# A change to a kernel

A Trainium2 kernel in raw Bass. Each change is traced through the code before it is run; then its result is given, and at the end why.

## The inputs

From the reference program:

~~~python
D_MODEL = 2048
BATCH = 1
SEQ = 512
DEPTH = 2
ROPE_THETA = 10000.0
ROPE_DIM = 64
Q_BLOCK = 128
NORM_EPS = 1e-6
NEG_INF = -1e30
DA_HEADS = 4
DA_QK_DIM = 64
DA_V_DIM = 128
DA_WIDTH = DA_HEADS * DA_V_DIM
DA_SUBLN_EPS = 1e-5
SW_HEADS = 16
SW_KV_HEADS = 2
SW_HEAD_DIM = 64
SW_WINDOW = 128
SW_WIDTH = SW_HEADS * SW_HEAD_DIM
SW_KV_WIDTH = SW_KV_HEADS * SW_HEAD_DIM
MLA_HEADS = 4
MLA_NOPE_DIM = 128
MLA_ROPE_DIM = 64
MLA_V_DIM = 128
MLA_Q_RANK = 512
MLA_KV_RANK = 512
MLA_WIDTH = MLA_HEADS * MLA_V_DIM
D_MIX = DA_WIDTH + SW_WIDTH + MLA_WIDTH
IN_SPLITS = (
    2 * DA_HEADS * DA_QK_DIM, 2 * DA_HEADS * DA_QK_DIM, DA_WIDTH, DA_WIDTH,
    SW_WIDTH, SW_KV_WIDTH, SW_KV_WIDTH, SW_WIDTH,
    MLA_Q_RANK, MLA_KV_RANK, MLA_ROPE_DIM, MLA_WIDTH,
)
D_IN = 5952
DEPTH_2 = 1
D_MIX_2 = D_MODEL
POOL_WIDTH = D_MIX_2 // 2
SSM_WIDTH = D_MIX_2 - POOL_WIDTH
POOL_WINDOWS = (2, 4, 8, 16)
N_POOL_GROUPS = len(POOL_WINDOWS)
POOL_GROUP = POOL_WIDTH // N_POOL_GROUPS
def setup_inputs(seed=0):
    out = dict(first_inputs(seed))
    for name, value in second_inputs(seed + 1).items():
        if name != "x":
            out[name + "_2"] = value
    return out
def setup_inputs(seed=0):
    import zlib
    import numpy as np
    out = dict(_drawn_inputs(seed))
    spreads = {}
    factors = {'diff_subln_w': 2.817,
     'sink_logits': 4.522,
     'mla_q_norm_w': 8.0,
     'mla_kv_norm_w': 8.0,
     'norm_gain_2': 8.0,
     'pool_scale_2': 23.295,
     'a_re_2': 64.0,
     'a_im_2': 62.968,
     'log_dt_2': 64.0,
     'b_re_2': 64.0,
     'b_im_2': 64.0,
     'c_re_2': 64.0,
     'c_im_2': 64.0,
     'final_gain_2': 7.711,
     'p_2': 8.0,
     'w_ple_2': 8.0,
     'w_ple_gate_2': 8.0}
    for name, (base, spread) in spreads.items():
        noise = np.random.default_rng([zlib.crc32(name.encode()), seed]).standard_normal(out[name].shape)
        drawn = base * np.exp(spread * noise) if base else spread * noise
        out[name] = __import__('jax').numpy.asarray(drawn.astype(out[name].dtype))
    for name, factor in factors.items():
        out[name] = (out[name] * factor).astype(out[name].dtype)
    return out
~~~

## The kernel

This version passes the check below. Parts that the changes do not touch are left out, as marked.

~~~python
from contextlib import ExitStack
import numpy as np
import concourse.bass as bass
from concourse import mybir
F32 = mybir.dt.float32
F32R = mybir.dt.float32r
BF16 = mybir.dt.bfloat16
I32 = mybir.dt.int32
ALU = mybir.AluOpType
ACT = mybir.ActivationFunctionType
AX = mybir.AxisListType.X
P = 128
T = 512
TT = T // P
D = 2048
KT = D // P
LAYERS = 2
# ... lines 18 to 33 left out
PARAM_LAYOUT = [("pre", 32), ("post", 32), ("sub", 2), ("qn", 8), ("kvn", 8), ("gain2", 16), ("pscale", 8),
# ... lines 35 to 118 left out
        self.eng, self.sem, self.n, self.i, self.per = eng, sem, 0, None, 0
    def link(self, ins):
        ins.then_inc(self.sem, 1)
        self.n += 1
        self.eng.wait_ge(self.sem, self.n if self.i is None else self.i * self.per + self.n)
# ... lines 124 to 134 left out
def build_program(nc, x, positions, w_in, w_uq, w_ukv, w_out, p_2, w_in_2, w_pool_2, w_glu_2, w_out_2, w_ple_2,
                  w_ple_gate_2, params, ssm_params, consts, out):
    at, UNITS, ROUNDS = plan_units()
    with ExitStack() as ctx:
        def sb(name, shape, dt=F32):
            return ctx.enter_context(nc.sbuf_tensor(name, shape, dt))
        def sem(name):
            return ctx.enter_context(nc.semaphore(name))
# ... lines 143 to 146 left out
        tiles = sb("tiles", [P, KT, T])
# ... lines 148 to 156 left out
        sin_t = sb("sin_t", [P, T])
        rstd = sb("rstd", [P, T])
        cst = sb("cst", [P, CONST["end"]])
        ones = sb("ones", [P, P])
# ... lines 161 to 165 left out
        ident, perm = cst[:, 0:128], cst[:, 452:580]
# ... lines 167 to 173 left out
        gate = att[:, 6144:7168].rearrange("p (f n) -> p f n", f=2)
        tanh_g = att[:, 7168:8192].rearrange("p (f n) -> p f n", f=2)
        sq = att[:, 8192:9216].rearrange("p (f n) -> p f n", f=2)
        rstd_lat = sq[:, 1]
# ... lines 178 to 185 stand in the diff
        def C(name, i=0, n=None):
            o, w = c_at[name]
            return col[:, o + i:o + i + (n or 1)]
        b_st = att[:, 0:2048].rearrange("p (k r n) -> p k r n", k=8, r=2)
        c_st = att[:, 2048:4096].rearrange("p (k r n) -> p k r n", k=8, r=2)
        cs_sn = [(att[:, 4096:4608], att[:, 4608:5120]), (cos_t[:], sin_t[:])]
# ... lines 192 to 201 left out
        tanh_s = [cos_t, sin_t]
# ... lines 203 to 222 left out
        gemm_ps = ctx.enter_context(nc.psum_tensor("gemm_ps", [P, 2, T], F32))
        s_ps = ctx.enter_context(nc.psum_tensor("s_ps", [P, 2, T], F32))
        to_ps = ctx.enter_context(nc.psum_tensor("to_ps", [P, 4, T], F32))
        t_ps, o_ps = to_ps[:, 0:2], to_ps[:, 2:4]
        a_scores = [s_ps[:, :, :], to_ps[:, 1:3]]
        x_dram = nc.dram_tensor("x_scratch", [P, KT, T], F32).ap()
        gate_dram = nc.dram_tensor("gate_scratch", [P, KT, T], F32).ap()
        ple_dram = nc.dram_tensor("ple_scratch", [P, LAYERS, 2, 2, T], F32).ap()
# ... lines 231 to 238 left out
        ready = sem("ready")
        dve_own, act_own = sem("dve_own"), sem("act_own")
        hi_done, act_ready = sem("hi_done"), sem("act_ready")
# ... lines 242 to 247 stand in the diff
        rot_in = [sem(f"rot_in{b}") for b in range(4)]
        gate_tanh, gate_done, gate_out = sem("gate_tanh"), sem("gate_done"), sem("gate_out")
        gates_in, x_back, x_out = sem("gates_in"), sem("x_back"), [sem(f"x_out{c}") for c in range(3)]
# ... lines 251 to 276 left out
        fin_gained, pool_scaled = sem("fin_gained"), sem("pool_scaled")
        fin_in, fin_scaled, fin_out = sem("fin_in"), sem("fin_scaled"), sem("fin_out")
        NORMS = {}
# ... lines 280 to 283 left out
        NORMS = {k: i for i, k in enumerate(order)}
# ... lines 285 to 288 left out
        SSQ = {"x0": 1, "cq0": 2, "ckv0": 3, "post0": 4, "x1": 5, "cq1": 6, "ckv1": 7, "post1": 8, "x2": 9, "fin": 10}
# ... lines 290 to 293 left out
        SCALE = {"A": 64 ** -0.5, "B": 64 ** -0.5, "C": 192 ** -0.5}
# ... lines 295 to 313 left out
        POOL_LAST = (2, 3, 0, 1)
        for l in range(LAYERS):
            for key, t0 in (("bg1", 8), ("bg0", 4), ("cg", 12), ("ag", 0)):
                for r in range(2):
# ... lines 318 to 323 stand in the diff
            def slot_free(u):
                sp.wait_ge(wlo_done, u + 1)
            def load(u, slot, dst, src, inc=32):
                sp.dma_start(dst, src).then_inc(raw_in[slot], inc)
# ... lines 328 to 333 left out
            def wide_cols(key, w, col0, pairs, after=0):
                u0 = at[key][0] + 4 * after
                with sp.Fori(0, pairs) as i:
# ... lines 337 to 339 left out
            def rotate(l, br, views, first=0):
                for k, (t, sems) in enumerate(views, first):
                    n = l * ROPE_N + ROPES[br] + k
                    for s, v in sems:
                        sp.wait_ge(s, v)
                    if n >= 4:
                        sp.wait_ge(roped, n - 3)
                    for p in range(0, P, 32):
                        sp.dma_start(rot[n % 4][p:p + 32], t[p ^ 32:(p ^ 32) + 32]).then_inc(rot_in[n % 4], 16)
            for l in range(LAYERS):
# ... lines 350 to 372 left out
                if l:
                    sp.wait_ge(ssq_out, SSQ[f"x{l}"])
                rotate(l, "C", [(tiles[:, 9], [(bank_taken[0], at[("uq", l)][1] + 4)]),
                                (tiles[:, 10], [(bank_taken[1], at[("uq", l)][1] + 4)]),
                                (tiles[:, 8], [(bank_taken[1], at[("ckr", l)][1] + 2)])])
# ... lines 378 to 391 left out
                for n in range(8):
                    slot_free(u0 + n)
                    load(None, n % 4, wide_slot(w_raw, n % 4), w[:, 2 * n:2 * n + 2, A_V:A_V + 512])
                    if n in (4, 7):
                        sp.wait_ge(p_tp, l * ATT_ITEMS + 16)
# ... lines 397 to 462 left out
            sp.wait_ge(ahead_out, 32 * LAYERS)
            for f in range(2):
                sp.wait_ge(bank_taken[f], at[("wo2", 0)][1] + 9)
            for l in range(LAYERS):
                for c in range(2):
                    for f in range(2):
# ... lines 469 to 483 stand in the diff
        @block.gpsimd
        def _(pool):
            pool.nop().then_inc(wlo_done, RING)
            with pool.Fori(0, UNITS // RING) as i:
                for s in range(RING):
                    for half in range(2):
                        k = slice(2 * half, 2 * half + 2)
# ... lines 491 to 499 stand in the diff
            split_to = [0]
            def split_one(u, slot, turn):
                act.wait_ge(raw_in[slot], turn * 32 + 32)
                act.wait_ge(mm_done, u * 2 + 2)
                for k in range(0, UK, 2):
                    act.copy(w_hi[:, slot, k:k + 2], w_raw[:, slot, k:k + 2]).then_inc(whi_done, 1)
# ... lines 506 to 522 left out
            def warm(norm):
                act.wait_ge(eps_set, 1)
                act.activation(C("warm", NORMS[norm]), C("eps"), ACT.Sqrt)
            def root(norm, warmed=False):
                i, to = NORMS[norm], rstd_lat if norm[0] == "c" else rstd[:]
                if not warmed:
                    warm(norm)
# ... lines 530 to 535 stand in the diff
                act.wait_ge(bank_taken[f], gate_rounds[n] + 2)
                if n:
                    act.wait_ge(gate_done, 2 * n)
                act.activation(tanh_g[:, f], gate[:, f], ACT.Tanh, scale=0.5).then_inc(gate_tanh, 1)
# ... lines 540 to 542 left out
            def exp_step(l, br, m):
# ... lines 544 to 549 left out
                if br == "B":
                    w0 = 0 if qb else 128
                    for j in range(4):
                        v = prob[n % 3][:, j * 256 + w0:(j + 1) * 256]
                        act.activation(v, v, ACT.Exp, bias=sm[:, 4 + j:5 + j], scale=SCALE[br],
                                       accum_out=sm[:, 8 + j:9 + j])
                    act.activation(sm[:, 12:16], sm[:, 16:20], ACT.Exp).then_inc(exped, 1)
                else:
                    nk = (qb + 1) * 128
                    for c in range(2 if br == "A" else 1):
                        src = s_ps[:, n % 2, 0:nk] if br == "C" else a_scores[n % 2][:, c, 0:nk]
                        last = act.activation(prob[n % 3][:, c * 512:c * 512 + nk], src, ACT.Exp,
                                              bias=sm[:, 4 + c:5 + c], scale=SCALE[br],
                                              accum_out=sm[:, 8 + c:9 + c])
                    last.then_inc(exped, 1)
            def pt_step(l, br, m):
# ... lines 566 to 570 left out
                if br == "B":
                    v = t_ps[:, :, :].rearrange("p a (s k q) -> p (a s) k q", s=2, k=2)
                    o = prob_t[:, b, :].rearrange("p (a k q) -> p a k q", a=4, k=2)
                    if qb:
                        act.copy(prob_t[:, b, :], t_ps[:, :, :].rearrange("p a n -> p (a n)")).then_inc(p_copied, 1)
                    else:
                        act.copy(o[:, :, 1], v[:, :, 1]).then_inc(p_copied, 1)
                else:
                    nk = (qb + 1) * 128
                    act.copy(prob_t[:, b, 0:nk], t_ps[:, 0, 0:nk]).then_inc(p_copied, 1)
            def split_y(l, i):
# ... lines 582 to 587 left out
                act.activation(act_hi[:, i], tiles[:, kt], ACT.Copy, scale=0.5).then_inc(hi_done, 1)
            def qk_split(l, i):
# ... lines 590 to 592 left out
                act.copy(qk_high(ROPE_A[i]), tiles[:, ROPE_A[i]]).then_inc(qk_hi, 1)
# ... lines 594 to 659 left out
            for l in range(LAYERS):
                through(("ckv", l), 4)
                root(f"cq{l}")
                for kt in range(4):
# ... lines 664 to 666 left out
                    act.copy(sub_hi[:, kt], tiles[:, 4 + kt]).then_inc(lat_hi, 1)
                through(("uq", l), 4)
                if l == 0:
# ... lines 670 to 673 left out
                    act.activation(C("elam", 0, 4), o_ps[:, 1, 0:4], ACT.Exp).then_inc(lam_exp, 1)
                through(("bg1", l), 2)
                root(f"ckv{l}")
                for kt in range(4):
                    act.wait_ge(lat_in, 8 * l + 4 + kt + 1)
                    act.wait_ge(mm_done, unit_end(("uq", l), 4))
                    act.copy(sub_hi[:, kt], tiles[:, kt]).then_inc(lat_hi, 1)
# ... lines 681 to 701 left out
                act.activation(att[:, 2048:4096], att[:, 2048:4096], ACT.Sqrt).then_inc(sub_sqrt, 1)
# ... lines 703 to 716 left out
                if l == LAYERS - 1:
                    act.wait_ge(roped, LAYERS * ROPE_N)
                    act.dma_start(sin_t[:, 0:POLE_COLS], ssm_params[:, 0:POLE_COLS]).then_inc(poles_in, 16)
# ... lines 720 to 725 left out
                    act.activation(half_sin, ang, ACT.Sin, scale=0.5)
# ... lines 727 to 729 left out
                for i in range(4):
                    act.copy(sub_hi[:, i], gates_b[:, 4 + i]).then_inc(ahead_hi, 1)
                through(("wo", l), 31)
                warm(f"post{l}")
                for f in range(2):
                    act.wait_ge(mm_done, unit_end(("wo", l), 31) + f + 1)
# ... lines 736 to 742 stand in the diff
                        act.copy(gates_b[:, 2 + 4 * f:4 + 4 * f, 256 * c:256 * c + 256],
                                 (s_ps, t_ps)[c][:, f, :].rearrange("p (k n) -> p k n", k=2)).then_inc(ahead_taken, 1)
                ahead_take(0)
                through(("wo", l), 32)
                for kt in range(KT):
# ... lines 748 to 753 left out
                    act.wait_ge(xnew, KT * l + kt + 1)
                    act.wait_ge(mm_done, unit_end(("wo", l), 32))
                    act.activation(act_hi[:, kt], tiles[:, kt], ACT.Copy,
                                   scale=C("pre", 16 + kt) if l == 0 else C("gain2", kt)).then_inc(hi_done, 1)
# ... lines 758 to 763 left out
                if l == LAYERS - 1:
# ... lines 765 to 773 left out
            def turns(n):
# ... lines 775 to 779 left out
                for h in range(2):
                    mark = own.mark(act.activation(s[:, h * CHUNKS:(h + 1) * CHUNKS], chunk_no, ACT.Identity,
                                                   bias=C("magic", 0), scale=scol[:, 1, 2 * n + h:2 * n + h + 1]))
                own.wait(mark)
                act.activation(s, s, ACT.Identity, bias=C("magic", 1)).then_inc(turns_done, 1)
            def trig(n):
# ... lines 786 to 789 left out
                act.activation(c, c, ACT.Sin, bias=C("half_pi"), scale=-TWO_PI_SAFE).then_inc(trig_done, 1)
            def gelu_square(k):
                act.wait_ge(gelu_y, k + 1)
                own.link(act.activation(o_ps[:, k % 2], tiles[:, 8 + k], ACT.Square))
                act.activation(o_ps[:, k % 2], o_ps[:, k % 2], ACT.Identity, bias=C("gelu_1"),
                               scale=0.044715).then_inc(gelu_sq, 1)
            def gelu(k):
                act.wait_ge(gelu_in, k + 1)
                act.activation(o_ps[:, k % 2], o_ps[:, k % 2], ACT.Tanh, scale=0.7978845608028654).then_inc(gelu_tanh, 1)
            def gates_out(r):
                act.wait_ge(ssm_tp, 4)
                if r:
                    act.wait_ge(gate_out, 16 * (SPILLED * LAYERS + r))
                for f in range(2):
                    act.wait_ge(mm_done, unit_end(("sg", 0), 4 * r + 3) + f + 1)
                    act.copy(gate_raw[:, f], gemm_ps[:, f, :]).then_inc(bank_taken[f], 1)
                for f in range(2):
                    act.wait_ge(bank_taken[f], at[("sg", 0)][1] + r + 2)
                act.wait_ge(gates_in, 16 * LAYERS)
# ... lines 809 to 847 left out
            def pool_split_hi(r):
                for k in range(2):
# ... lines 850 to 852 left out
                    act.copy(sub_hi[:, 2 * (r % 2) + k], tiles[:, 2 * GROUPS[r] + k]).then_inc(pool_hi, 1)
# ... lines 854 to 856 left out
            act.wait_ge(ahead_out, 32 * LAYERS)
# ... lines 858 to 870 left out
            for k in range(8):
                act.activation(act_hi[:, k], tiles[:, 8 + k], ACT.Copy, scale=0.5).then_inc(hi_done, 1)
# ... lines 873 to 880 left out
            def split_y2(kt):
                if kt == 0:
                    act.wait_ge(y_ready, LAYERS * Y_GATED + 1)
                if kt == 8:
                    act.wait_ge(y_ready, LAYERS * Y_GATED + 2)
                    act.wait_ge(mm_done, unit_end(("glu", 0), 20))
                act.activation(act_hi[:, (kt + 8) % 16], tiles[:, kt], ACT.Copy,
                               scale=0.5 if kt < 8 else 0.25).then_inc(hi_done, 1)
            for r in range(8):
                last = glu_unit(r, 1)
                through(("glu", 0), last)
                act.wait_ge(mm_done, unit_end(("glu", 0), last) + 1)
# ... lines 893 to 896 left out
                act.activation(tanh2, gemm_ps[:, 0, :], ACT.Tanh, scale=0.5).then_inc(bank_taken[0], 1)
# ... lines 898 to 904 left out
            for kt in range(8, KT):
# ... lines 906 to 910 left out
            for k in range(2):
                act.copy(sub_hi[:, k], p_feat[:, k]).then_inc(pt_hi, 1)
            through(("wo2", 0), 34)
            act.wait_ge(mm_done, unit_end(("wo2", 0), 34))
            for kt in range(KT):
                act.wait_ge(bank_taken[kt % 2], at[("wo2", 0)][1] + kt // 2 + 2)
                act.copy(act_hi[:, kt], tiles[:, kt]).then_inc(hi_done, 1)
# ... lines 918 to 921 left out
            with act.Fori(0, 7) as i:
                u0, r0 = at[("pleg", 0)]
                for s in range(RING - 1):
                    split_one(i * RING + (u0 + RING + s), s, i + (u0 + RING) // RING)
                for f in range(2):
                    if f:
                        split_one(i * RING + (u0 + 2 * RING - 1), RING - 1, i + (u0 + RING) // RING)
# ... lines 929 to 947 stand in the diff
            tt, ts, stt = dve.tensor_tensor, dve.tensor_scalar, dve.scalar_tensor_tensor
            def round_done(key, last_unit, f):
                dve.wait_ge(mm_done, last_unit * 2 + (2 * RING + 2 * at[key][0] + f + 1))
            def take(f, dst, scale=rstd, ps=gemm_ps):
                if scale is None:
                    dve.tensor_copy(dst, gemm_ps[:, f, :]).then_inc(bank_taken[f], 1)
                else:
                    tt(dst, ps[:, f, :], scale[:], ALU.mult).then_inc(bank_taken[f], 1)
            def lo_part(version, kt, scale, place=None):
                slot = kt if place is None else place
                dve.wait_ge(hi_done, VERS[version] + slot + 1)
                if scale is None:
                    ins = tt(act_lo[:, slot], tiles[:, kt], act_hi[:, slot].bitcast(F32), ALU.subtract)
                else:
                    ins = stt(act_lo[:, slot], tiles[:, kt], scale, act_hi[:, slot].bitcast(F32), ALU.mult, ALU.subtract)
                ins.then_inc(act_ready, 1)
            def square_sum(first):
                for kt in range(4):
# ... lines 966 to 968 left out
                    else:
# ... lines 970 to 973 left out
                        else:
                            ins.then_inc(ssq_in, 1)
            def rms(norm, dst=None):
                to = rstd_lat if norm[0] == "c" else rstd[:]
# ... lines 978 to 983 stand in the diff
                own.wait(mark)
            def latent(l, which, first, gain):
                n0 = 8 * l + 4 * which
                for kt in range(5):
                    if kt < 4:
                        stt(tiles[:, first + kt], tiles[:, first + kt], C(gain, 4 * l + kt), rstd_lat,
# ... lines 990 to 1004 left out
            def gate_end(n):
                for f in range(2):
                    dve.wait_ge(gate_tanh, 2 * n + f + 1)
                    stt(gate[:, f], tanh_g[:, f], 1.0, gate[:, f], ALU.add, ALU.mult).then_inc(gate_done, 1)
# ... lines 1009 to 1032 left out
            def max_step(l, br, m):
# ... lines 1034 to 1039 left out
                if br == "B":
                    w0 = 0 if qb else 128
                    dve.wait_ge(p_tp, n - 2)
                    for j in range(4):
                        last = dve.tensor_tensor_reduce(prob[n % 3][:, 256 * j + w0:256 * j + 256],
                                                        s_ps[:, j // 2, j % 2 * 256 + w0:j % 2 * 256 + 256],
                                                        band[:, w0:256], 1.0, -3e38, ALU.add, ALU.max, sm[:, j:j + 1])
                    last.then_inc(shifted, 1)
                    dve.wait_ge(shifted, l * 16 + m + 1)
                    sink, neg_sink = (C(k, 16 * l + 4 * h, 4).rearrange("p (s a) -> p a s", s=2)
# ... lines 1050 to 1200 left out
            for l in range(LAYERS):
# ... lines 1202 to 1220 left out
                        dve.tensor_copy(C("rcol", 0, 4), t_ps[:, 0, :].rearrange("p (t n) -> p t n", t=4)[:, :, 0])\
# ... lines 1222 to 1238 left out
                rope(l, "C", [tiles[:, 9]])
# ... lines 1240 to 1246 left out
                        rope(l, "C", [tiles[:, 10], tiles[:, 8]], 1)
# ... lines 1248 to 1261 left out
                        ins = ts(tiles[:, 8 + 2 * b + t], (s_ps, o_ps)[b][:, t, :], C("rcol", 2 * b + t), None, ALU.mult)
# ... lines 1263 to 1290 left out
                for f, dst in enumerate((k_b, v_feat)):
                    round_done(("bkv", l), 3, f)
                    tt(dst, o_ps[:, f, :], rstd[:], ALU.mult).then_inc(kv_taken, 1)
# ... lines 1294 to 1302 left out
                dve.tensor_copy(v_b, o_ps[:, 0, :].rearrange("p (t n) -> p t n", t=4)).then_inc(v_in, 1)
# ... lines 1304 to 1316 left out
                for first, count in ((0, 2), (2, 2), (4, 3)):
                    with dve.Fori(0, count) as i:
# ... lines 1319 to 1326 left out
                    own.leave(count)
# ... lines 1328 to 1332 left out
                    if l == LAYERS - 1 and first == 0:
                        pole_angles()
                    elif l == LAYERS - 1 and first == 2:
                        pole_inputs()
                dve.nop().then_inc(ssq_in, 1)
# ... lines 1338 to 1344 stand in the diff
                    if kt < KT:
                        if kt >= 14:
                            dve.wait_ge(bank_taken[kt % 2], at[("wo", l)][1] + 9)
                        if kt:
                            dve.wait_ge(xnew, KT * l + kt)
                        own.link(tt(o_ps[:, 1, :], tiles[:, kt], o_ps[:, 0, :], ALU.mult))
                        stt(tiles[:, kt], o_ps[:, 1, :], C("post", 16 * l + kt), wide[:, kt],
                            ALU.mult, ALU.add).then_inc(xnew, 1)
                    if 1 <= kt <= KT:
                        dve.wait_ge(xnew, KT * l + kt)
                        lo_part(f"x{l + 1}", kt - 1, pre[kt - 1])
                    if 10 <= kt < 16:
                        dve.wait_ge(sq_done, KT * (l + 1) + kt - 1)
# ... lines 1358 to 1364 left out
                dve.wait_ge(sq_done, KT * (l + 2))
                own.link(tt(wide[:, 14], wide[:, 14], wide[:, 15], ALU.add))
                dve.nop().then_inc(ssq_in, 1)
            rms(f"x{LAYERS}")
# ... lines 1369 to 1372 left out
            for s in x_out[:2]:
                dve.wait_ge(s, 16 * LAYERS)
# ... lines 1375 to 1399 left out
            dve.wait_ge(x_out[2], 16 * LAYERS)
# ... lines 1401 to 1603 left out
            for r in range(8):
# ... lines 1605 to 1607 left out
                stt(tiles[:, 8 + r], tanh2, 1.0, gemm_ps[:, 1, :], ALU.add, ALU.mult).then_inc(bank_taken[1], 1)
# ... lines 1609 to 1622 left out
                if r == 2:
                    dve.wait_ge(wp_taken, 8)
                    dve.nop().then_inc(y_ready, 1)
# ... lines 1626 to 1630 left out
            dve.wait_ge(x_back, 16 * (LAYERS + 1))
# ... lines 1632 to 1636 left out
            def ple_take(r):
# ... lines 1638 to 1640 left out
                dve.tensor_copy(wide[:, 2 * r:2 * r + 2], (s_ps, o_ps)[r % 2][:, :, :]).then_inc(ple_taken, 1)
# ... lines 1642 to 1654 left out
            dve.wait_ge(ahead_back, 16 * 4 * LAYERS)
            own.link(dve.memset(cos_t[:], 0.0))
            for f in range(2):
                dve.nop().then_inc(pleg_tanh, 1)
            with dve.Fori(0, 7) as i:
                own.enter(i, 6)
                for f in range(2):
# ... lines 1662 to 1664 left out
                    stt(w, sq[:, f], 1.0, w, ALU.add, ALU.mult).then_inc(pleg_tanh, 1)
                    dve.wait_ge(pleg_tanh, i * 2 + (f + 3))
                    own.link(stt(t, w, 0.5, t, ALU.mult, ALU.add))
                    own.link(tt(sin_t[:], t, t, ALU.mult))
                    own.link(tt(cos_t[:], cos_t[:], sin_t[:], ALU.add))
            own.leave(7)
            dve.nop().then_inc(ssq_in, 1)
            for f in range(2):
                w, t = wide[:, 14 + f], tiles[:, 14 + f]
                dve.wait_ge(bank_taken[f], 7 + (at[("pleg", 0)][1] + 2))
# ... lines 1675 to 1686 stand in the diff
            sub_op = (sub_hi, sub_lo)
            def product(ps, left_hi, left_lo, right_hi, right_lo, first, last):
                pe.matmul(ps, left_hi, right_hi, start=first, stop=False, skip_group_check=True)
                pe.matmul(ps, left_hi, right_lo, start=False, stop=False, skip_group_check=True)
                return pe.matmul(ps, left_lo, right_hi, start=False, stop=last, skip_group_check=True)
            def unit(u, slot, rnd, banks, op, k0, nk, first, last, ps=gemm_ps, ready=None):
                pe.wait_ge(wlo_done, u + (RING + 1))
                for f, jobs in enumerate(banks):
# ... lines 1695 to 1698 left out
                    for n, job in enumerate(jobs):
                        for k in range(nk):
                            st, en = first and k == 0, last and k == nk - 1
# ... lines 1702 to 1704 left out
                            if job[0] == "f":
                                mm = product(ps[:, f, :], job[1](w_hi[:, slot, k]), job[1](w_lo[:, slot, k]),
                                             a_hi, a_lo, st, en)
                            else:
                                _, t, c, w, o = job
                                mm = product(gemm_ps[:, f, o:o + w], a_hi[:, t * 128:(t + 1) * 128],
                                             a_lo[:, t * 128:(t + 1) * 128], w_hi[:, slot, k, c:c + w],
                                             w_lo[:, slot, k, c:c + w], st and n == 0, en)
                    if len(banks) == 1:
                        mm.then_inc(mm_done, 2)
                    elif jobs:
                        mm.then_inc(mm_done, 1)
# ... lines 1717 to 1719 left out
            def tokens_unit(u, slot, op, k0, first, last):
                pe.wait_ge(wlo_done, u + (RING + 1))
                hi, lo = wide_slot(w_hi, slot), wide_slot(w_lo, slot)
                for t in range(TT):
                    for k in range(2):
                        a_hi, a_lo = (v[:, k0 + k, t * 128:(t + 1) * 128] for v in op)
                        mm = product((s_ps, o_ps)[t // 2][:, t % 2, :], a_hi, a_lo, hi[:, k], lo[:, k],
                                     first and k == 0, last and k == 1)
                    if t % 2:
                        mm.then_inc(mm_done, 1)
# ... lines 1730 to 1741 left out
            def ones_product(norm, squares=(sq[:, 0],), lasts=None):
                pe.wait_ge(ssq_in, SSQ[norm])
                for i, s in enumerate(squares):
                    if i and lasts is not None:
# ... lines 1746 to 1759 stand in the diff
                for k in range(2):
                    mm = product((s_ps, t_ps)[c][:, f, :], sub_hi[:, 2 + k, cut], sub_lo[:, 2 + k, cut], sub_hi[:, k],
                                 sub_lo[:, k], k == 0, k == 1)
                mm.then_inc(ahead_mm, 1)
            def first_pairs(key, version, layers_done):
                u0, r0 = at[key]
                for j in range(4):
# ... lines 1767 to 1771 left out
                    for k in range(UK):
                        first, last, kt = j == 0 and k == 0, j == 3 and k == 3, 4 * j + k
                        pe.wait_ge(hi_done, VERS[version] + kt + 1)
                        for p, f, w in groups:
                            ps, slot = (gemm_ps, s_ps)[p][:, f, :], (2 * j + p) % RING
                            if first and p and layers_done:
                                pe.wait_ge(ahead_taken, 4 * layers_done - 2)
                            pe.matmul(ps, w_hi[:, slot, k, w], act_hi[:, kt], start=first, stop=False, skip_group_check=True)
                            pe.matmul(ps, w_lo[:, slot, k, w], act_hi[:, kt], start=False, stop=False, skip_group_check=True)
                        ready_tiles(version, kt + 1)
                        for p, f, w in groups:
                            ps, slot = (gemm_ps, s_ps)[p][:, f, :], (2 * j + p) % RING
                            mm = pe.matmul(ps, w_hi[:, slot, k, w], act_lo[:, kt], start=False, stop=last,
                                           skip_group_check=True)
                            if k == UK - 1:
                                mm.then_inc(mm_done, 1)
            def rope(l, br, views, first=0):
                for k, (t, sems) in enumerate(views, first):
# ... lines 1790 to 1794 left out
            def score_step(l, br, m):
# ... lines 1796 to 1811 left out
                if br == "B":
# ... lines 1813 to 1816 left out
                    for a in range(2):
                        for s in range(2):
                            mm = pe.matmul(s_ps[:, a, s * 256 + w0:(s + 1) * 256],
# ... lines 1820 to 1822 left out
                    mm.then_inc(scores, 1)
# ... lines 1824 to 1839 left out
                for c in range(2) if br == "A" else (n % 2,):
                    mm = pe.matmul((a_scores[n % 2] if br == "A" else s_ps)[:, c, q], ident_b[:], mask_b[:],
                                   start=False, stop=True, skip_group_check=True)
                mm.then_inc(scores, 1)
            def tp_step(l, br, m):
# ... lines 1845 to 1853 left out
                for a, k in blocks:
                    mm = pe.transpose(t_ps[:, a, k * 128:(k + 1) * 128],
                                      prob[n % 3][:, a * 512 + k * 128:a * 512 + (k + 1) * 128], ident)
                mm.then_inc(p_tp, 1)
            def pv_step(l, br, m):
# ... lines 1859 to 1868 left out
                if br == "B":
                    g = h // 2
                    for s in range(2):
                        for a in range(2):
                            for k in range(0 if qb else 1, 2):
                                mm = pe.matmul(o_ps[64 * a:64 * a + 64, s, q],
# ... lines 1875 to 1877 left out
                else:
                    v0 = 8 if br == "A" else 4
                    for k in range(qb + 1):
                        mm = pe.matmul(o_ps[:, 1 if br == "A" else h % 2, q], tiles[:, v0 + k, h * 128:(h + 1) * 128],
# ... lines 1882 to 1900 left out
            for l in range(LAYERS):
# ... lines 1902 to 1908 left out
                for j in range(4):
                    pe.wait_ge(wlo_done, u0 + j + (RING + 1))
                    for k in range(UK):
                        mm = product(t_ps[:, 1, :], w_hi[:, j, k, 0:128], w_lo[:, j, k, 0:128], act_hi[:, 4 * j + k],
# ... lines 1913 to 1923 left out
                for t in range(TT):
                    mm = pe.transpose(t_ps[:, 0, t * 128:(t + 1) * 128], rstd[:, t * 128:(t + 1) * 128], ident)
# ... lines 1926 to 1939 left out
                for k in range(4):
                    mm = product(gemm_ps[:, 1, :], w_hi[:, 3, k, 0:128], w_lo[:, 3, k, 0:128], sub_hi[:, k],
                                 sub_lo[:, k], k == 0, k == 3)
                mm.then_inc(mm_done, 2)
# ... lines 1944 to 1970 left out
                for j in range(4):
                    one_pair(("bq0", l), 0, j)
                    if j == 2:
                        pe.wait_ge(sub_sq, l + 1)
                        pe.wait_ge(p_copied, l * ATT_ITEMS + 32)
                        for k in range(4):
                            mm = pe.matmul((s_ps if k < 2 else t_ps)[:, k % 2, :], ones[:],
                                           att[:, 512 * k:512 * k + 512], start=True, stop=True)
                        mm.then_inc(sub_mm, 1)
                pe.wait_ge(o_taken, 12 * l + 8)
                for j in range(4):
                    unit(at[("bkv", l)][0] + j, j, None, PAIR, wide_op, j * UK, UK, j == 0, j == 3, o_ps)
# ... lines 1983 to 1986 left out
                for j in range(4):
                    one_pair(("bq", l), 1, j)
                    if j == 1:
                        pe.wait_ge(kv_taken, 2 * l + 2)
                        for t in range(TT):
                            mm = pe.transpose(o_ps[:, 0, t * 128:(t + 1) * 128], v_feat[:, t * 128:(t + 1) * 128], ident)
                        mm.then_inc(v_tp, 1)
# ... lines 1994 to 1999 left out
                for j in range(2, 4):
                    one_pair(("wo", l), 0, j, tiles_of=f"y{l}")
                pairs(("wo", l), 7, first=1)
                for j in range(4):
# ... lines 2004 to 2011 stand in the diff
            first_pairs(("si", 0), f"x{LAYERS}", LAYERS)
            pe.wait_ge(ahead_taken, 4 * LAYERS)
            one_pair(("si", 0), 2, 0, ps=t_ps)
            ones_product(f"x{LAYERS}", [wide[:, 0], wide[:, 14]])
            for j in range(1, 4):
                one_pair(("si", 0), 2, j, ps=t_ps)
            def state_rows(v):
                for k in range(8):
                    for r in range(2):
                        ps = (s_ps if k < 4 else t_ps)[:, k % 4 // 2, (k % 2) * 256 + r * 128:(k % 2) * 256 + r * 128 + 128]
                        mm = pe.transpose(ps, c_raw[:, r, k].rearrange("p d n -> p (d n)") if v == 1 else bd[:, r, k], ident)
                mm.then_inc(ssm_tpc, 1)
# ... lines 2024 to 2036 left out
            for n in range(32):
                k, q = n // 4, n % 4
                for r in range(2):
                    mm = pe.matmul(o_ps[32 * q:32 * q + 32, 0, 32 * k:32 * k + 32], bd[:, r, k, 32 * q:32 * q + 32],
                                   c_st[:, k, r, 32 * q:32 * q + 32], start=r == 0, stop=r == 1)
            mm.then_inc(ssm_tpc, 1)
# ... lines 2043 to 2047 left out
            def inputs_step(m):
# ... lines 2049 to 2057 left out
                for r in range(2):
# ... lines 2059 to 2061 left out
                    for h, ch in enumerate(chs):
                        mm = pe.matmul(ps[h], ab_st[ch, k, r], x_k[ch, 0], start=False, stop=True)
                        if r == 1:
                            mm.then_inc(bu_done, 1)
# ... lines 2066 to 2087 left out
            done = 4
            for m in range(STEPS):
                for u in range(done, units_by(m)):
                    one_pair(("sg" if u < 16 else "pg" if u < 32 else "pi", 0), u % 16 // 4, u % 4)
                done = units_by(m)
# ... lines 2093 to 2137 left out
            def ple_product(r):
# ... lines 2139 to 2141 left out
                unit(u, u % RING, None, PAIR, sub_op, 0, 2, True, True, (s_ps, o_ps)[r % 2])
# ... lines 2143 to 2153 left out
            for j in range(4):
                one_pair(("pleg", 0), 0, j, tiles_of="h")
            pairs(("pleg", 0), 7, first=1)
            for j in range(4):
# ... lines 2158 to 2164 stand in the diff
    import numpy as _np
    import concourse.bacc as _bacc
    from concourse import mybir as _mybir
    from concourse.bass_utils import run_bass_kernel_spmd as _run
# ... lines 2169 to 2183 left out
    args.append(nc.dram_tensor("out_dram", (P, KT, T), _mybir.dt.float32, kind="ExternalOutput").ap())
    build_program(nc, *args)
    r = _run(nc, [arrays], core_ids=[0])
    return _np.ascontiguousarray(r.results[0]["out_dram"].transpose(2, 1, 0)).reshape(1, T, D)
~~~

## The check

Each version is built for the chip and then run in the instruction-level simulator with its race detector on. The run must end, and the outputs must be finite and agree with the reference within bounds. A version can fail by a data race, a semaphore race, a deadlock, NaN or inf, wrong values, a read of memory that it has not written, or a refusal by the build. The simulator fills memory that was never written with NaN and refuses most reads of bytes that still belong to an earlier tile.

## Change 1, to the kernel above

~~~diff
--- before.py
+++ after.py
@@ -178,8 +178,10 @@
         rot = [att[:, T * b:T * b + T] for b in range(4)]
         wide = att[:, 0:8192].rearrange("p (k n) -> p k n", k=KT)
         last_sqs = [rstd[:], sq[:, 1]]
+        inv_diag = rstd[:].rearrange("p (t n) -> p t n", t=TT)
         c_at, n = {}, 0
-        for name, w in PARAM_LAYOUT + [("prod", 4), ("lam", 2), ("elam", 4), ("rcol", 4), ("half_pi", 1), ("magic", 2), ("eps", 1), ("warm", 10), ("gelu_1", 1), ("neg_sink", 32)]:
+        for name, w in PARAM_LAYOUT + [("prod", 4), ("lam", 2), ("elam", 4), ("rcol", 4), ("half_pi", 1), ("magic", 2), ("eps", 1), ("warm", 10), ("gelu_1", 1), ("neg_sink", 32), ("root4", 4),
+                                       ("inv4", 4)]:
             c_at[name] = (n, w)
             n += w
         assert n <= 240
@@ -242,6 +244,7 @@
         sq_done = sem("sq_done")
         ssq_in, ssq_out, sqrt_done, rstd_done = (sem(k) for k in ("ssq_in", "ssq_out", "sqrt_done", "rstd_done"))
         eps_set, last_sq = sem("eps_set"), sem("last_sq")
+        inv_ready, spread_done = sem("inv_ready"), sem("spread_done")
         rcol_tp, rcol_done = sem("rcol_tp"), sem("rcol_done")
         lat_in, lat_hi, lat_ready = sem("lat_in"), sem("lat_hi"), sem("lat_ready")
         rope_mm, roped = sem("rope_mm"), sem("roped")
@@ -318,6 +321,7 @@
                     gate_rounds.append(at[(key, l)][1] + r)
                     gate_tile.append(t0 + 2 * r)
         N_PAR = 2
+        POOL_FROM = 11
         block = ctx.enter_context(nc.Block())
         @block.sync
         def _(sp):
@@ -469,15 +473,14 @@
                         sp.dma_start(wide[:, 8 + 4 * l + 2 * c + f].rearrange("p (k n) -> p k n", k=2),
                                      ple_dram[:, l, f, :, 256 * c:256 * c + 256]).then_inc(ahead_back, 16)
             wide_cols(("pleg", 0), wpg, UC, 7, after=1)
-            for c in range(6):
-                sp.wait_ge(fin_scaled, 2 * c + 2)
-                sp.dma_start(out[:, 2 * c:2 * c + 2, :], tiles[:, 2 * c:2 * c + 2, :]).then_inc(fin_out, 16)
-                if c % 2:
-                    k = 12 + c // 2 if c < 5 else 14
-                    sp.wait_ge(pool_scaled, c // 2 + 1 if c < 5 else 4)
-                    n = 1 if c < 5 else 2
-                    sp.dma_start(out[:, k:k + n, :], tiles[:, k:k + n, :]).then_inc(fin_out, 16)
-            sp.wait_ge(fin_out, 144)
+            def store(done, count, k, n):
+                sp.wait_ge(done, count)
+                sp.dma_start(out[:, k:k + n, :], tiles[:, k:k + n, :]).then_inc(fin_out, 16)
+            for c in range(5):
+                store(fin_scaled, 2 * c + 2, 2 * c, 2)
+                store(pool_scaled, c + 1, POOL_FROM + c, 1)
+            store(fin_scaled, POOL_FROM, 10, 1)
+            sp.wait_ge(fin_out, 16 * 11)
             for s in x_out:
                 sp.wait_ge(s, 16 * LAYERS)
             sp.wait_ge(gate_out, 16 * (SPILLED * LAYERS + 8))
@@ -491,9 +494,9 @@
                         pool.wait_ge(whi_done, i * (2 * RING) + (2 * s + half + 1))
                         ins = pool.tensor_tensor(w_lo[:, s, k], w_raw[:, s, k], w_hi[:, s, k].bitcast(F32), ALU.subtract)
                     ins.then_inc(wlo_done, 1)
-            pool.wait_ge(fin_gained, 5)
-            for kt in range(12, KT):
-                pool.tensor_tensor(tiles[:, kt], tiles[:, kt], rstd[:], ALU.mult).then_inc(pool_scaled, 1)
+            for kt in range(POOL_FROM, KT):
+                pool.wait_ge(fin_gained, max(4, kt - POOL_FROM + 2))
+                pool.tensor_tensor(tiles[:, kt], tiles[:, kt], sin_t[:], ALU.mult).then_inc(pool_scaled, 1)
         @block.scalar
         def _(act):
             own = Chain(act, act_own)
@@ -530,6 +533,10 @@
                 act.wait_ge(ssq_out, i + 1)
                 act.activation(to, o_ps[:, 0, :], ACT.Sqrt, bias=C("eps"),
                                scale=1.0 / (512 if norm[0] == "c" else D)).then_inc(sqrt_done, 1)
+            def token_root(norm):
+                act.wait_ge(ssq_out, NORMS[norm] + 1)
+                act.activation(C("root4", 0, 4), o_ps[:, 1, 0:4], ACT.Sqrt, bias=C("eps"),
+                               scale=1.0 / D).then_inc(sqrt_done, 1)
             def split_act(version, kt, src, scale):
                 act.activation(act_hi[:, kt], src, ACT.Copy, scale=scale).then_inc(hi_done, 1)
             def gate_step(n, f):
@@ -736,7 +743,7 @@
                     if f:
                         act.wait_ge(ssq_in, SSQ[f"post{l}"])
                     act.activation(last_sqs[f], gemm_ps[:, f, :], ACT.Square).then_inc(last_sq, 1)
-                root(f"post{l}", warmed=True)
+                token_root(f"post{l}")
                 def ahead_take(c):
                     act.wait_ge(ahead_mm, 4 * l + 2 * c + 2)
                     for f in range(2):
@@ -929,19 +936,26 @@
                     act.wait_ge(mm_done, i * 8 + (unit_end(("pleg", 0), 3) + f + 1))
                     act.wait_ge(pleg_tanh, i * 2 + (f + 1))
                     act.activation(sq[:, f], gemm_ps[:, f, :], ACT.Tanh, scale=0.5).then_inc(bank_taken[f], 1)
+            def gained(kt):
+                act.activation(tiles[:, kt], tiles[:, kt], ACT.Copy, scale=C("fgain", kt)).then_inc(fin_gained, 1)
             for f in range(2):
                 act.wait_ge(mm_done, unit_end(("pleg", 0), 31) + f + 1)
                 act.wait_ge(pleg_tanh, 14 + f + 1)
                 act.activation(sq[:, f], gemm_ps[:, f, :], ACT.Tanh, scale=0.5).then_inc(bank_taken[f], 1)
                 if f:
                     warm("fin")
+                else:
+                    act.wait_ge(ssq_in, SSQ["fin"])
+                    for kt in (POOL_FROM, POOL_FROM + 1):
+                        gained(kt)
                 act.wait_ge(fin_in, f + 1)
-                act.wait_ge(ssq_in, SSQ["fin"])
                 act.activation((rstd, sin_t)[f][:], tiles[:, 14 + f], ACT.Square).then_inc(last_sq, 1)
-            root("fin", warmed=True)
-            for kt in range(12, KT):
-                own.link(act.activation(tiles[:, kt], tiles[:, kt], ACT.Copy, scale=C("fgain", kt)))
-                act.nop().then_inc(fin_gained, 1)
+            token_root("fin")
+            gained(POOL_FROM + 2)
+            act.wait_ge(spread_done, LAYERS + 1)
+            act.copy(sin_t[:], o_ps[:, 0, :]).then_inc(fin_gained, 1)
+            for kt in range(POOL_FROM + 3, KT):
+                gained(kt)
         @block.vector
         def _(dve):
             own = Chain(dve, dve_own)
@@ -978,6 +992,12 @@
                 dve.wait_ge(sqrt_done, NORMS[norm] + 1)
                 dve.reciprocal(to if dst is None else dst, to).then_inc(rstd_done, 1)
                 dve.wait_ge(rstd_done, NORMS[norm] + 1)
+            def token_rms(norm, done):
+                dve.wait_ge(sqrt_done, NORMS[norm] + 1)
+                own.link(dve.reciprocal(C("inv4", 0, 4), C("root4", 0, 4)))
+                tt(inv_diag, ident.unsqueeze(1).broadcast_to([P, TT, P]),
+                   C("inv4", 0, 4).unsqueeze(2).broadcast_to([P, TT, P]), ALU.mult).then_inc(inv_ready, 1)
+                dve.wait_ge(spread_done, done)
             def scale_raw(first, count):
                 for k in range(first, first + count):
                     mark = own.mark(tt(tiles[:, k], tiles[:, k], rstd[:], ALU.mult))
@@ -1338,7 +1358,7 @@
                 for f in range(2):
                     dve.wait_ge(last_sq, 2 * l + f + 1)
                     dve.tensor_copy(tiles[:, 14 + f], gemm_ps[:, f, :]).then_inc(bank_taken[f], 1)
-                rms(f"post{l}", o_ps[:, 0, :])
+                token_rms(f"post{l}", l + 1)
                 dve.wait_ge(x_back, 16 * (l + 1))
                 pre = [C("pre", 16 + kt) if l == 0 else C("gain2", kt) for kt in range(KT)]
                 for kt in range(KT + 2):
@@ -1675,12 +1695,9 @@
                 stt(w, sq[:, f], 1.0, w, ALU.add, ALU.mult).then_inc(pleg_tanh, 1)
                 dve.wait_ge(pleg_tanh, 14 + f + 3)
                 stt(t, w, 0.5, t, ALU.mult, ALU.add).then_inc(fin_in, 1)
-            dve.wait_ge(sqrt_done, NORMS["fin"] + 1)
-            dve.reciprocal(o_ps[:, 1, :], rstd[:]).then_inc(rstd_done, 1)
-            dve.wait_ge(rstd_done, NORMS["fin"] + 1)
-            dve.tensor_copy(rstd[:], o_ps[:, 1, :]).then_inc(fin_gained, 1)
-            for kt in range(12):
-                stt(tiles[:, kt], tiles[:, kt], C("fgain", kt), o_ps[:, 1, :], ALU.mult, ALU.mult).then_inc(fin_scaled, 1)
+            token_rms("fin", LAYERS + 1)
+            for kt in range(POOL_FROM):
+                stt(tiles[:, kt], tiles[:, kt], C("fgain", kt), o_ps[:, 0, :], ALU.mult, ALU.mult).then_inc(fin_scaled, 1)
         @block.tensor
         def _(pe):
             wide_op = (act_hi, act_lo)
@@ -1746,14 +1763,22 @@
                         pe.wait_ge(last_sq, lasts + i)
                     mm = pe.matmul(o_ps[:, 0, :], ones[:], s, start=i == 0, stop=i == len(squares) - 1)
                 mm.then_inc(ssq_out, 1)
+            def token_sums(square, first, last):
+                for t in range(TT):
+                    mm = pe.matmul(o_ps[:, 1, t:t + 1], square[:, t * P:(t + 1) * P], ones[:, 0:1], start=first and t == 0,
+                                   stop=last, skip_group_check=True)
+                return mm
             def first_square(norm, square):
                 pe.wait_ge(ssq_in, SSQ[norm])
-                pe.matmul(o_ps[:, 0, :], ones[:], square, start=True, stop=False, skip_group_check=True)
-            def last_squares(squares, lasts):
-                for i, s in enumerate(squares):
-                    pe.wait_ge(last_sq, lasts + i + 1)
-                    mm = pe.matmul(o_ps[:, 0, :], ones[:], s, start=False, stop=i == 1, skip_group_check=True)
-                mm.then_inc(ssq_out, 1)
+                token_sums(square, True, False)
+            def last_square(square, count, last):
+                pe.wait_ge(last_sq, count)
+                mm = token_sums(square, False, last)
+                if last:
+                    mm.then_inc(ssq_out, 1)
+            def spread(count):
+                pe.wait_ge(inv_ready, count)
+                pe.matmul(o_ps[:, 0, :], ones[:], rstd[:], start=True, stop=True).then_inc(spread_done, 1)
             def ple_ahead(l, c, f):
                 cut = slice(256 * c + 128 * f, 256 * c + 128 * f + 128)
                 pe.wait_ge(ahead_ready, 4 * l + 4)
@@ -2004,8 +2029,10 @@
                     one_pair(("wo", l), 7, j)
                     if j == 2:
                         first_square(f"post{l}", sq[:, 0])
+                last_square(last_sqs[0], 2 * l + 1, False)
+                last_square(last_sqs[1], 2 * l + 2, True)
                 ple_ahead(l, 0, 0)
-                last_squares(last_sqs, 2 * l)
+                spread(l + 1)
                 ple_ahead(l, 0, 1)
                 ple_ahead(l, 1, 0)
                 ple_ahead(l, 1, 1)
@@ -2158,7 +2185,9 @@
                 one_pair(("pleg", 0), 7, j)
                 if j == 2:
                     first_square("fin", cos_t[:])
-            last_squares([rstd[:], sin_t[:]], 2 * LAYERS)
+            last_square(rstd[:], 2 * LAYERS + 1, False)
+            last_square(sin_t[:], 2 * LAYERS + 2, True)
+            spread(LAYERS + 1)
 _INS = ["x", "positions", "w_in", "w_uq", "w_ukv", "w_out", "p_2", "w_in_2", "w_pool_2", "w_glu_2", "w_out_2",
         "w_ple_2", "w_ple_gate_2"]
 def kernel(**inputs):
~~~

### Trace

1. Hunks in order.
 - 178: `inv_diag`, a view of `rstd` as [P, 4, 128]; columns `root4` and `inv4` (4 each) join `col`, under `assert n <= 240`.
 - 242: semaphores `inv_ready`, `spread_done`.
 - 318, 469: `POOL_FROM = 11`; SP stores through `store`, final count `fin_out` 176.
 - 491: Pool scales tiles 11 to 15 by `sin_t`, waiting `fin_gained`.
 - 530, 736: ACT `token_root` reads `o_ps[:, 1, 0:4]`, writes `root4`, increments `sqrt_done`; it replaces `root` for post.
 - 929: ACT final section with `gained`, `spread_done` wait, copy of `o_ps[:, 0]` to `sin_t`.
 - 978, 1338, 1675: DVE `token_rms` replaces `rms` for post and the open-coded reciprocal for fin; tiles 0 to 10 on DVE.
 - 1746, 2004, 2158: PE `token_sums`, `last_square`, `spread`; sums go to `o_ps[:, 1, 0:4]`, the spread to `o_ps[:, 0]`.

2. Token sums. `pe.matmul(o_ps[:, 1, t:t + 1], square[:, t * P:(t + 1) * P], ones[:, 0:1], start=first and t == 0, ...)`. Stationary operand is [128 features, 128 tokens], moving is [128, 1], output is [128 tokens, 1]. Do four columns in one bank spoil each other's accumulation? Only the t = 0 matmul of `first_square` has start. Per the Trainium skill's PSUM page, that clears the bits of the whole bank over the written quadrants and a later matmul without it overwrites where the bit is clear. Columns 1 to 3 therefore overwrite first, and the two `last_square` calls add on all four. The interleaved `one_pair` of j = 3 targets another PSUM tensor by its printed uses. The sums are right.

3. Does bank `o_ps[:, 1]` have a live reader when `first_square` writes it? In fin, the last printed users are `ple_product` and `ple_take`, whose copy `(s_ps, o_ps)[r % 2][:, :, :]` reads both banks in one instruction; any order that covered the old write to bank 0 covers bank 1. In post, branch B's `o_ps[64 * a:64 * a + 64, s, q]` uses both banks for s = 0, 1 in each item; its take lines are left out, so this cannot be fully closed, but nothing printed contradicts it.

4. Square root. `token_root("post0")` waits `ssq_out >= NORMS["post0"] + 1`; `last_square(last_sqs[1], 2, True)` provides that increment on its last matmul. `last_square(rstd, 1)` waits `last_sq >= 1` and `last_square(sq[:, 1], 2)` waits 2, matching the ACT increments of layer 0; layer 1 waits 3 and 4. `sqrt_done` still gets one increment per norm. These counts hold.

5. The diagonal. `token_rms` waits `sqrt_done`, computes `inv4` from `root4`, links, then writes `inv_diag` over `rstd`. Is `rstd` still read by PE as a square? `sqrt_done` follows `ssq_out`, which the last token matmul raises; the matmuls on `rstd` are earlier, and the Trainium skill's TensorE page says matmuls complete in program order. Closed. `spread` waits `inv_ready >= l + 1` and computes ones.T @ diag, which puts inv[t] at every partition of column t. The value matches the old reciprocal in `o_ps[:, 0]`.

6. Could PE, ACT and DVE block each other here? PE order is last squares, `ple_ahead(l, 0, 0)`, `spread`. ACT runs `token_root` straight after the `last_sq` increments, needing only `ssq_out`. DVE needs `sqrt_done`, then gives `inv_ready`; PE then gives `spread_done`. No cycle in this stretch. For layer 0 `spread_done` reaches 1 and the new-x loop runs. Its `tt(o_ps[:, 1, :], ...)` overwrites bank 1 after `sqrt_done`, so ACT's read is over.

7. Waits that went with the removed code. The old post call was `rms(f"post{l}", o_ps[:, 0, :])`, and `rms` contains `dve.reciprocal(...).then_inc(rstd_done, 1)` and then `dve.wait_ge(rstd_done, NORMS[norm] + 1)`. `token_rms` increments `inv_ready` instead and never touches `rstd_done`. Is the remaining wait in `rms` rebased? No: the context lines of hunk 978 still say `NORMS[norm] + 1`, and no hunk alters `NORMS`.

8. Numbers. The list that builds `NORMS` is left out. Its order can be cross-checked: `ssq_out` is raised once per norm and waited at `NORMS + 1`, while SP waits the same semaphore at `SSQ[f"x{l}"]`, with x0 1, cq0 2, ckv0 3, post0 4, x1 5, cq1 6, ckv1 7, post1 8, x2 9, fin 10. `warm` also has 10 columns. So `NORMS["x1"] + 1` is 5 and `NORMS["x2"] + 1` is 9.
 Before: `rstd_done` is 3 after ckv0, 4 after post0, 5 after x1, and x1's wait of 5 is met.
 After: 3 after ckv0, still 3 after post0, 4 by x1's own reciprocal. DVE then waits for 5. The only printed increments are in `rms`, on DVE itself behind that wait; fin's explicit one has been removed.

9. Might an unseen line make up the difference? The printed `rms(f"x{LAYERS}")` alone needs 9. Printed increments up to and including it are x0, cq0, ckv0, x1, cq1, ckv1, x2: seven. The hidden lines are unchanged, and in the passing version the ten norms already gave exactly the waited counts; two spare hidden increments would have made the old waits meaningless. No rescue is visible. The first stop is x1, after layer 0.

10. Remaining places, briefly. Fin: `fin_gained` gets tiles 11, 12, 13, then the `sin_t` copy as 4, then 5 and 6 for tiles 14 and 15. Pool waits max(4, kt − 9): 4, 4, 4, 5, 6; correct. The copy to `sin_t` follows `spread_done` 3, which follows PE's reading of `sin_t`. SP: `fin_scaled` 2, 4, 6, 8, 10, then 11 for tile 10; `pool_scaled` 1 to 5; eleven stores give 176. Consistent, but not reached.

11. Legality. `ident` and `inv4` broadcast by zero steps are SBUF inputs of a DVE `tensor_tensor`, both from partition 0; `o_ps[:, 1, 0:4]` is read by ACT, which may read PSUM. Eight more columns against 240 cannot be totalled, since part of `PARAM_LAYOUT` is left out.

12. Weighing. The bank reuse in step 3 and the column total in step 11 are only unconfirmed. The missing `rstd_done` increments are certain on every schedule: DVE should stop in `rms("x1")` with `rstd_done` at 4 against a wait of 5, and the other engines then starve behind it. The expected first failure is a deadlock.

Verdict before the run: it deadlocks (chance of passing: 4 in 100).

### Result

The version deadlocked.

~~~text
DeadlockException: Deadlock detected!
simulate(): machine quiescent with 45 timeline(s) still parked — deadlock:
  core 0 I-13289: parked on SemWait { wait: SyncWait { sync_type: semaphore, id: 121, ant_name: Some("ssq_in"), wait_mode: sem_ge_imm, wait_value: Some(6), wait_reg: None }, receive_overhead_ns: 29 }
  core 0 I-13306:
~~~

## Trying a fix

Steps 7 to 9 found this: `rms("x1")` waits for `rstd_done` 5 with only 4 given. The parked wait, `ssq_in` 6, is `SSQ["cq1"]`, likely PE starving behind DVE. The message is cut before naming DVE's wait. The reciprocal in `token_rms` can carry the increment, for fin too.

~~~diff
--- before.py
+++ after.py
@@ -995,5 +995,6 @@
             def token_rms(norm, done):
                 dve.wait_ge(sqrt_done, NORMS[norm] + 1)
-                own.link(dve.reciprocal(C("inv4", 0, 4), C("root4", 0, 4)))
+                dve.reciprocal(C("inv4", 0, 4), C("root4", 0, 4)).then_inc(rstd_done, 1)
+                dve.wait_ge(rstd_done, NORMS[norm] + 1)
                 tt(inv_diag, ident.unsqueeze(1).broadcast_to([P, TT, P]),
                    C("inv4", 0, 4).unsqueeze(2).broadcast_to([P, TT, P]), ALU.mult).then_inc(inv_ready, 1)
~~~

Each of the ten norms again raises `rstd_done` once, so post0 reaches 4, x1 reaches 5 and fin reaches 10. The wait also orders `inv4` before its use, which the removed link did. `own` counts return to the earlier ones. The open risks lie in what the deadlock hid: the final section, where ACT and DVE both read `o_ps[:, 0]`, and any left-out wait that the removed code satisfied. Chance of passing: 83 in 100.

The patched version failed with a data race.

~~~text
PsumBankConflict: PSUM bank conflict (core 0): Activation READ(to_ps) and the earlier DVE READ(to_ps) both use PSUM bank 6, partitions 0-31, and nothing orders them: the earlier instruction is DVE instruction #2146 and engine Activation is only synchronized with DVE instructions through #2135. Two engines may not access one 2048-byte PSUM bank within the same 32-partition quadrant at the same time, reads included and whether or not their bytes overlap (here partitions 0-127 on DVE and 0-127 on Activation): the bank is one single-ported RAM per partition and the hardware does not arbitrate. On trn2 the NEFF runs to completion and NRT reports TRAINIUM_NC_ERROR_TYPE_PSUM_COLLISION (NRT_EXEC_COMPLETED_WITH_ERR, code 1004), a colliding read can return corrupted data and a colliding Activation or DVE write is mostly dropped; measured for every pairing of a PE write, an Activation read or write and a DVE read or write in one block, clean across quadrants and across banks. Order the two with a semaphore wait, or put them on different banks. (neuron-cc's scheduler fences such pairs, in a pass
~~~

### A second try, on top of the first

The first try's cause held: the deadlock is gone, and a fault it hid now shows. By the PSUM tensors' order and sizes, bank 6 is `o_ps[:, 0]`. In fin both engines read it after `spread_done` 3: ACT in `act.copy(sin_t[:], o_ps[:, 0, :])`, DVE in the `fin_scaled` loop, so #2146 is likely one of those. `spread_done` orders both reads after PE's write, but neither after the other. The change added the ACT copy; before it DVE alone read the reciprocal there. A repair can put one read after the other. The copy is the fourth `fin_gained` increment, so a DVE wait for 4 does it. Holding ACT back until DVE's eleven reads end would also do, but would delay Pool's `sin_t`. Post is free of this: its printed ACT reads after `spread` use `s_ps` and `t_ps`.

~~~diff
--- before.py
+++ after.py
@@ -1698,4 +1698,5 @@
                 stt(t, w, 0.5, t, ALU.mult, ALU.add).then_inc(fin_in, 1)
             token_rms("fin", LAYERS + 1)
+            dve.wait_ge(fin_gained, 4)
             for kt in range(POOL_FROM):
                 stt(tiles[:, kt], tiles[:, kt], C("fgain", kt), o_ps[:, 0, :], ALU.mult, ALU.mult).then_inc(fin_scaled, 1)
~~~

DVE's reads of `o_ps[:, 0]` now follow ACT's copy. All four counted increments come from ACT in order, and increments 5 and 6 follow them. No cycle arises: the copy needs `spread_done` 3, and DVE has raised `inv_ready` before it waits. The tiles that DVE scales stay disjoint from those that ACT and Pool scale, and the stores keep their counts. What remains is a later fault in the stores or in the values, which looks unlikely. Chance of passing: 90 in 100.

The patched version passed the check.

The run confirms both repairs in the simulator; the patched version was not run on a chip. The patch cures the collision and gives up the overlap between ACT's copy and DVE's first scaling. One statement of the second try is false: before the change the reciprocal was not "there" but in the other bank, `dve.reciprocal(o_ps[:, 1, :], rstd[:])`. Naming #2146 was an inference.

## Why change 1 failed

Two rules decide the case. An absolute wait needs every increment that it counts. The code sets this one: the removed `rms` call gave each post norm its own increment, and that protected the later waits. A chip would hang too; the Trainium skill's page on debugging hangs lists unsatisfiable semaphore waits as a cause.

The second rule is that two engines may not be in one PSUM bank and quadrant at once, even if both only read. It is stated in the second message. A semaphore that puts both reads behind PE's write says nothing of their order to each other.

Before the change ACT did not read the reciprocal in PSUM. DVE wrote it to `o_ps[:, 1, :]`, copied it to `rstd` itself and used it in its own `stt` loop, while Pool read `rstd` in SBUF. The change gave the copy to ACT, to `sin_t`, and left DVE reading the same bank. On a chip such a run ends with an error status, and a colliding read can return corrupted data.

The trace in hindsight. The forecast of a deadlock was right, and steps 7 and 8 decided it. Step 9 is false where it calls the seven increments printed: the body of `rms` shows the increment, but of those seven calls only `rms(f"x{LAYERS}")` is printed, and the others stand in left-out lines. The `NORMS` order in step 8 was inferred from SSQ. The first message and the first repaired run support the count and the order. Step 11's column doubt is settled, because the program was built; step 3's rests on unseen takes, though the passing run accepted the bank reuse.

Step 10 checked counts and the reuse of `sin_t`, but did not ask which engines read `o_ps[:, 0]` after `spread_done` 3. The run with only the deadlock repaired stopped at that fault, and the patched version passed once those reads were ordered.

To carry over. When a call that raises a running semaphore is replaced in a kernel with absolute waits, list every semaphore the old call incremented and recount every later wait on each one. When one increment releases two engines, check also that they do not then use the same PSUM bank and quadrant with nothing to order one use after the other.
